# A change to a kernel

A Trainium2 kernel in raw Bass. Each change is traced through the code before it is run; then its result is given, and at the end why.

## The inputs

From the reference program:

~~~python
D_MODEL = 2048
BATCH = 1
SEQ = 256
DEPTH = 1
GRID_W = 64
CTX_LEN = 256
D_MIX = D_MODEL
D_ATTN = D_MIX // 2
D_RWKV = D_MIX - D_ATTN
HEAD_DIM = 64
N_HEADS_A = D_ATTN // HEAD_DIM
N_KV_HEADS = 4
GQA_GROUP = N_HEADS_A // N_KV_HEADS
WINDOW = 128
BLOCK = 128
BAND = BLOCK + 2 * WINDOW
ROPE_BASE = 10000.0
RWKV_HEAD = 64
N_HEADS_R = D_RWKV // RWKV_HEAD
D_DECAY_LORA = max(32, int(round(1.8 * D_RWKV ** 0.5 / 32)) * 32)
D_AAA_LORA = max(32, int(round(1.8 * D_RWKV ** 0.5 / 32)) * 32)
D_GATE_LORA = max(32, int(round(0.6 * D_RWKV ** 0.8 / 32)) * 32)
D_FF = -(-(8 * D_MODEL) // (3 * 256)) * 256
NORM_EPS = 1e-6
LNX_EPS = 64e-5
MASK_VALUE = -1e30
ATTN_SPLITS = (D_ATTN, N_KV_HEADS * HEAD_DIM, N_KV_HEADS * HEAD_DIM)
RWKV_SPLITS = (D_RWKV, D_RWKV, D_RWKV, D_DECAY_LORA, D_DECAY_LORA, D_AAA_LORA, D_AAA_LORA, D_GATE_LORA)
D_IN_ATTN = sum(ATTN_SPLITS)
D_IN_RWKV = sum(RWKV_SPLITS)
D_IN = D_IN_ATTN + D_IN_RWKV
F32 = jnp.float32
DEPTH_2 = 2
def setup_inputs(seed=0):
    out = dict(first_inputs(seed))
    for name, value in second_inputs(seed + 1).items():
        if name != "x":
            out[name + "_2"] = value
    return out
def setup_inputs(seed=0):
    import zlib
    import numpy as np
    out = dict(_drawn_inputs(seed))
    spreads = {}
    factors = {'attn_sink': 8.0,
     'k_a': 4.019,
     'lnx_g': 7.203,
     'lnx_b': 8.0,
     'norm_b_2': 8.0,
     'mem_norm_g_2': 8.0,
     'kv_norm_g_2': 8.0,
     'final_norm_g_2': 2.727}
    for name, (base, spread) in spreads.items():
        noise = np.random.default_rng([zlib.crc32(name.encode()), seed]).standard_normal(out[name].shape)
        drawn = base * np.exp(spread * noise) if base else spread * noise
        out[name] = jnp.asarray(drawn.astype(out[name].dtype))
    for name, factor in factors.items():
        out[name] = (out[name] * factor).astype(out[name].dtype)
    return out
~~~

## The kernel

This version passes the check below. Parts that the changes do not touch are left out, as marked.

~~~python
import itertools
from collections import Counter
from contextlib import ExitStack
import numpy as np
import concourse.bass as bass
from concourse import mybir
F32 = mybir.dt.float32
F32R = mybir.dt.float32r
ALU = mybir.AluOpType
ACT = mybir.ActivationFunctionType
AX = mybir.AxisListType
MUL, ADD, SUB, MAX = ALU.mult, ALU.add, ALU.subtract, ALU.max
T = 256
NRAW = 6
NW = 4
AHEAD = 3
NEG = -1e30
# ... lines 18 to 25 stand in the diff
    + ["silu_s", "silu_v", "part_s", "ada_end", "mod_v"]
    + ["sq_s", "sum_mm", "mean_v", "root_s", "rms_v"]
# ... lines 28 to 34 left out
    + ["mh_mm", "mh_s", "mh_v", "rh_mm", "rh_s", "rh_v", "rh_g", "dh_mm", "dh_s", "dh_v"]
)
# ... lines 37 to 51 stand in the diff
        names += [*itertools.islice(modulation, before), ("w_k", 0, kg)]
    for name, nts, beside in BESIDE:
        for w in [(name, nt, kg) for nt in nts for kg in range(4)]:
            names += [w, *itertools.islice(modulation, beside)]
# ... lines 56 to 60 left out
    add("w_out", range(4, 8))
    def in_turns(name_a, a, name_b, b):
        names.extend(t for kg in range(4) for t in ((name_a, a, kg), (name_b, b, kg)))
    for k0, k1 in ((0, 4), (4, 8), (8, 11)):
# ... lines 65 to 72 stand in the diff
    for h in range(1, 4):
        add("w_in_a", [24 + h, 28 + h])
    for p in range(4):
        add("w_in_a", [p, 4 + p, 8 + 2 * p, 16 + 2 * p, 9 + 2 * p, 17 + 2 * p])
    def begun(name):
# ... lines 78 to 84 left out
    for p in range(8):
        add("w_in_b", [p, 8 + p, 16 + p])
        add("w_kv", [p, 16 + p, 32 + p, 8 + p, 24 + p, 40 + p])
        add("w_in_b", [24 + p])
# ... lines 89 to 95 stand in the diff
TILES = weight_stream()
GATE = next(t.j for t in TILES if t.name == "w_out")
RWKV_DONE = 4
def run_all(*gens):
    live = list(gens)
    while live:
        for g in list(live):
            for _ in range(g[1]):
                if next(g[0], "end") == "end":
                    live.remove(g)
                    break
# ... lines 107 to 114 left out
def rest(g):
    for _ in g:
        pass
# ... lines 118 to 123 left out
def limited(g, n):
    for _ in range(n):
        if next(g, "end") == "end":
            return
        yield
def chain(*gens):
    for g in gens:
        yield from g
# ... lines 132 to 148 left out
class Program:
    own_sem = None
    end_sem = None
    def __init__(self, mem, io, out, sems, table, e=None):
        self.A, self.io, self.out, self.sems, self.table = mem.__getitem__, io, out, sems, table
        self.e, self.live = (e, True) if e is not None else (Silent(), False)
        self.seen, self.count, self.i, self.split, self.gate, self.g = {}, Counter(), 0, 0, GATE, 0
# ... lines 156 to 158 left out
    def sig(self, name, key, by=1):
        self.count[name] += by
        if self.live:
            assert self.table[name, key] == self.count[name], (name, key)
        else:
            assert (name, key) not in self.table, (name, key)
            self.table[name, key] = self.count[name]
        return self.sems[name]
    def wait_ge(self, name, key):
        if not self.live:
            return
        v = self.table[name, key]
        if v > self.seen.get(name, 0):
            self.seen[name] = v
            self.e.wait_ge(self.sems[name], v)
    def own(self):
        return self.sig(self.own_sem, self.count[self.own_sem])
    def wait_own(self):
        if self.count[self.own_sem]:
            self.wait_ge(self.own_sem, self.count[self.own_sem] - 1)
# ... lines 179 to 187 left out
    def bank(self, b, name, key):
        pass
# ... lines 190 to 195 left out
    def cst(self, name, n):
        o = COLS[name]
        return self.cs[:, o:o + n]
    def names(self):
        A = self.A
# ... lines 201 to 204 left out
        self.xt, self.mix, self.mod, self.sc, self.sc16 = A("x"), A("mix"), A("mod"), A("sc"), A("sc16")
        self.gs, self.cols, self.phc = A("gs"), A("cols"), A("phc")
# ... lines 207 to 212 left out
        wk = A("work")
        self.work4 = [wk[:, 1024 * i:1024 * i + 1024].rearrange("p (c n) -> p c n", c=4) for i in range(7)]
# ... lines 215 to 220 stand in the diff
        self.gd = wk[:, 7168:7680].rearrange("p (c n) -> p c n", c=2)
        self.kT, self.qT, self.rT = A("xk"), A("hb_q"), A("hb_r")
        self.ts, self.ts_rem = self.cst("ts", 56), A("tsr")
# ... lines 224 to 228 left out
        self.parts = [wk[:, 7168 + 256 * i:7424 + 256 * i] for i in range(2)]
# ... lines 230 to 256 left out
        self.cos2, self.sin2 = self.phc[:, 0:256], self.phc[:, 256:512]
    def schedule(self):
# ... lines 259 to 267 stand in the diff
        both = [(fb, 0, "B", 128 * fb, "both", 0) for fb in range(2)]
        xonly = self.xonly
# ... lines 270 to 285 stand in the diff
        run_all((dense, 1), (limited(attention, 20), 1), (self.key_norms(), 1))
        self.rwkv_lora()
# ... lines 288 to 296 left out
        self.f2 = self.fence()
        self.reload_x()
# ... lines 299 to 310 stand in the diff
                rest(self.gemm("ffn2", n, range(k0, k1), self.halved("B", "HB"), "v2",
                               lambda j, n=n, part=part: self.ev_x(j, n, 5, 4 if part == 2 else None), kbase=k0))
# ... lines 313 to 328 left out
        self.norm_in_place(1, 7)
        self.end()
# ... lines 331 to 339 stand in the diff
    def squares(self, r):
        yield from range(6)
    def next_tile(self, name, nt, kg):
        i = self.i
        self.i += 1
        t = TILES[i]
        assert (t.name, t.nt, t.kg) == (name, nt, kg), (t.name, t.nt, t.kg, name, nt, kg)
        self.split_ahead(i)
        return t
# ... lines 349 to 353 left out
    def split_tile(self, t):
        pass
    def raw_of(self, t):
# ... lines 357 to 377 stand in the diff
        return 6 if R < 2 else 2 + R % 2 if R < 10 else 7
# ... lines 379 to 389 stand in the diff
        pool = 2 if self.ada_active else 4
        self.g = -(-self.g // nb) * nb
        job = Job((name, nt, kbase), [(self.g + b) % pool for b in range(nb)], outs[0][2][0] == "W")
        self.g += nb
        for b, at in enumerate(job.banks):
            self.bank(at, "ev_" + frees[0], (job.key, b if frees[1:] else 0))
        begun = set()
        kgs = list(kgs)
        for at, kg in enumerate(kgs):
# ... lines 399 to 416 left out
        for lay in range(2):
# ... lines 418 to 420 left out
    def dense(self):
        self.ada_active = True
        last = []
# ... lines 424 to 445 left out
    normed = attn = no_steps
# ... lines 447 to 514 left out
        for _ in range(2):
# ... lines 516 to 519 left out
        for _ in adv:
# ... lines 521 to 561 left out
        self.gate = len(TILES)
# ... lines 563 to 584 left out
        for i, _ in enumerate(g):
# ... lines 586 to 615 left out
    def pipeline(self, groups, ratio, normed, later=iter(())):
        heads = None
        for tiles, after in groups:
# ... lines 619 to 627 left out
    def pipeline_tight(self, groups):
        before = None
        for tiles, after in groups:
            def part(ts):
# ... lines 632 to 639 left out
            before = after([m for m, _ in made])
# ... lines 641 to 697 left out
        for _ in range(2):
# ... lines 699 to 718 left out
class Tensor(Program):
# ... lines 720 to 723 left out
    def bank(self, b, name, key):
        if b in self.leaves:
            self.wait_ge(*self.leaves[b])
        self.leaves[b] = (name, key)
# ... lines 728 to 734 left out
    def squares(self, r):
        yield
        self.bank(6, "mean_v", r)
        for q in range(4):
            self.wait_ge("sq_s", (r, q))
            for c in range(4):
                m = self.e.matmul(self.X(2)[:, 0:T], self.ones, self.work4[q][:, c, :], start=(q == 0 and c == 0), stop=(q == 3 and c == 3))
            m.then_inc(self.sig("sum_mm", (r, q)), 1)
            yield
        yield
    def normed(self, k, r, dst):
        shift = k in SHIFTED
        for c in range(16):
            self.ready[dst, c] = ("n_lo_v" if shift or c % 2 == 0 else "n_lo_g", (k, c))
            yield
# ... lines 750 to 758 stand in the diff
            k = 4 * t.kg + g
            m = self.e.matmul(self.G(b)[32 * g:32 * g + 32, 0:256], self.sc16[:, 32 * k:32 * k + 32], raw[:, g, :],
                              start=(t.kg == 0), stop=(t.kg == 3), skip_group_check=True)
        m.then_inc(self.sig("ada_mm", t.a), 1)
    def ada_sum(self, nt):
        self.wait_ge("part_s", nt)
        part = self.part(nt)
        for fb in range(2):
            m = self.e.matmul(self.G(self.ada_bank(nt))[:, 256 + 2 * fb:258 + 2 * fb], part[:, 128 * fb:128 * fb + 128], self.cst("sel", 2),
                              start=True, stop=True, skip_group_check=True)
        m.then_inc(self.sig("ada_end", nt), 1)
    def products(self, t, job, outs, w, kg, begun, final):
        hi, lo = (v.rearrange("p (c n) -> p c n", c=4) for v in self.hi_lo(t))
        self.wait_ge("hi", t.n)
        self.wait_ge("lo_g" if t.n % 2 else "lo_v", t.n)
        for kc in range(4):
            for n, (bi, off, kind, c0, acts, tb) in enumerate(outs):
# ... lines 776 to 778 left out
                if acts == "both":
                    self.wait_ge(*self.ready["HA", k])
                    self.wait_ge(*self.ready["HB", k])
# ... lines 782 to 869 left out
    def key_norms(self):
        squares = self.A("sq2")
# ... lines 872 to 881 left out
    def key_scales(self):
        squares = self.A("sq")
# ... lines 884 to 1179 left out
        at = lambda m: self.ring[m % len(self.ring)]
# ... lines 1181 to 1213 left out
class Scalar(Program):
    own_sem, end_sem = "own_s", "end_s"
    def act(self, out, in_, func, **kw):
        return self.e.activation(out, in_, func, **kw)
# ... lines 1218 to 1226 left out
    def squares(self, r):
        src = (self.m32, self.mix[:, 0:16, :], self.xt)[r]
        for q in range(4):
            if r:
                self.wait_ge(("ld_ctx", "ld_x")[r - 1], 3)
                self.wait_ge("sum_mm", (r - 1, q))
            else:
                self.wait_ge(f"ld_mem{q}", 0)
            self.act(self.work4[q], src[:, 4 * q:4 * q + 4, :], ACT.Square).then_inc(self.sig("sq_s", (r, q)), 1)
            yield
        yield
        self.root(r)
        yield
# ... lines 1240 to 1242 left out
    def normed(self, k, r, dst):
        hi = self.acts[dst][0]
        if k == 6:
            self.wait_fence(self.f6)
        for c in range(16):
            self.wait_ge("n_tmp", (k, c))
            if c == 0 and dst in self.used:
                self.wait_ge("mm", self.used[dst])
            tmp = self.norm_tm(k, c)[0]
            if k in SHIFTED:
                a = self.act(hi[:, c, :], tmp, ACT.Identity, bias=self.shift(k)[:, c:c + 1])
            else:
                a = self.act(hi[:, c, :], tmp, ACT.Copy)
# ... lines 1256 to 1265 stand in the diff
        self.wait_ge(f"raw{t.j % NRAW}", t.j)
        if t.n >= NW:
            self.wait_ge("mm", t.n - NW)
        if t.j >= GATE:
            self.wait_fence(self.f1)
        self.act(hi, self.raw_of(t), ACT.Copy).then_inc(self.sig("hi", t.n), 1)
    def ev_mem(self, job, m):
        self.wait_ge("mm", job.n)
# ... lines 1274 to 1279 left out
    def ev_shift2(self, job, dst, c, f):
        self.wait_ge("mm", job.n)
        self.wait_ge("gain_v", "ts")
        for fb in range(2):
            self.act(dst[:, c + fb, :], self.G(job.banks[fb]), ACT.Copy,
                     scale=self.ts_rem[:, f + fb:f + fb + 1]).then_inc(self.sig("own_part", (job.key, fb)), 1)
    def rope_raw(self, R, bank, off, w, scale, key):
        if R >= 4:
            self.wait_ge("rope_v", (R - 4, "add"))
        self.act(self.tm[R % 4], self.G(bank)[:, off:off + w], ACT.Copy, scale=scale).then_inc(self.sig("ev_s", key), 1)
    def ev_kA(self, job):
        self.wait_ge("mm", job.n)
# ... lines 1292 to 1295 left out
    def ev_vA(self, job):
        self.wait_ge("mm", job.n)
# ... lines 1298 to 1300 left out
    def ev_q(self, job, n):
        self.wait_ge("mm", job.n)
# ... lines 1303 to 1305 left out
    def ev_r(self, job, n):
        self.wait_ge("mm", job.n)
        self.wait_fence(self.hb_free)
        for fb in range(2):
            f = 2 * n + fb
            self.act(self.rT[:, f, :], self.G(job.banks[0])[:, 256 * fb:256 * fb + 256], ACT.Copy,
# ... lines 1312 to 1318 stand in the diff
        for fb in range(2):
            self.wait_ge("ev_v", (job.key, fb - 1))
            self.act(self.gd[:, fb, :], self.gd[:, fb, :], ACT.Tanh, scale=0.5).then_inc(self.sig("own_part", (job.key, "t", fb)), 1)
    def attn(self):
# ... lines 1323 to 1329 left out
        def soft(j):
            c, p, k = j // 2, self.pbuf[j % 2], 8 * (j % 8)
            self.wait_ge("at_v", (j, "nm"))
            for half in range(2):
                self.act(p[:, half, :], p[:, half, :], ACT.Exp, bias=self.cols[:, k + 2 + half:k + 3 + half],
                         accum_out=self.cols[:, k + 4 + half:k + 5 + half]).then_inc(self.sig("at_s", (j, half, "e")), 1)
# ... lines 1336 to 1344 left out
        def result(j):
            c, qb = divmod(j, 2)
            if qb:
                self.wait_ge("at_mm", (j, "o"))
                self.act(self.mix[:, c, :], self.X(3)[:, 0:256], ACT.Copy).then_inc(self.sig("at_s", (c, "out")), 1)
# ... lines 1350 to 1362 left out
                context(j + 2)
            yield
# ... lines 1365 to 1370 stand in the diff
        self.wait_ge("rope_v", (9, "add"))
        for i, (dst, name) in enumerate((("rwc", "rwkv_c"), ("wup", "w_up"), ("w0r", "w0"))):
# ... lines 1373 to 1378 stand in the diff
        self.act(to_b[:, 0], b[:, 0, :, ::-1], ACT.Tanh).then_inc(self.sig("kk_s", "lora1"), 1)
        self.act(to_f[:, 1], f[:, 1], ACT.Copy).then_inc(self.sig("kk_s", "lora2"), 1)
# ... lines 1381 to 1383 left out
    def key_norms(self):
        self.wait_fence(self.hb_free)
        for c in range(8):
            if c >= 2:
                self.wait_ge("kk_mm", c - 2)
            self.act(self.A("sq2")[:, c % 2, :], self.kT[:, c, :], ACT.Square, scale=self.cst("k_k", 8)[:, c:c + 1]).then_inc(self.sig("kk_s", ("sq", c)), 1)
# ... lines 1390 to 1396 left out
    def key_scales(self):
        inverse = self.A("inv")
        self.wait_ge("mm", self.used["HA"])
        for c in range(8):
            self.wait_ge("kk_v", "rc")
            self.act(self.A("sq")[:, c, :].rearrange("p (b h n) -> p b h n", b=4, h=2),
                     inverse[:, :, c, :].unsqueeze(3).to_broadcast([128, 4, 2, 64]), ACT.Copy).then_inc(self.sig("kk_s", ("wide", c)), 1)
# ... lines 1404 to 1412 left out
    def bonus_a(self, c, k):
# ... lines 1414 to 1416 left out
        for d in range(2):
            at = 32 + 8 * d + c
            self.act(self.th[:, c % 2, d, :], self.ps[:, k + d, 0:256], ACT.Tanh, bias=self.cols[:, at:at + 1],
                     scale=0.5).then_inc(self.sig("out_s", (c, "th" if d else "th0")), 1)
# ... lines 1421 to 1423 left out
        self.act(rk, rk, ACT.Identity, scale=self.cols[:, 16 + c:17 + c], bias=self.cols[:, 24 + c:25 + c]).then_inc(self.sig("out_s", (c, "rk1")), 1)
# ... lines 1425 to 1435 left out
        self.act(lw, lw, ACT.Tanh, scale=0.5).then_inc(self.sig("pre_s", (n, "lw0")), 1)
        self.wait_ge("pre_s", (n, "lw0"))
        self.act(lw, lw, ACT.Identity, scale=-0.5 * DECAY, bias=self.A("hk")[:, 16:17]).then_inc(self.sig("pre_s", (n, "lw")), 1)
# ... lines 1439 to 1444 left out
        self.act(t, t, ACT.Tanh, scale=0.5).then_inc(self.sig("pre_s", (n, "t")), 1)
# ... lines 1446 to 1496 left out
    def split_mix(self, key, dst, c, n, src):
# ... lines 1498 to 1501 left out
        else:
            for last in self.used_before.values():
                self.wait_ge("mm", last)
            b = key[0] == "w_out_b"
            if key[1] >= 4:
                self.wait_ge("mh_v", (7 if b else 3, "mix"))
            elif b:
                self.wait_ge("dh_v", (4 * key[1] + 3, "mix"))
            else:
                self.wait_ge("rh_g", 2 * key[1] + 1)
        self.act(self.acts[dst][0][:, c:c + n, :], self.mix[:, src:src + n, :], ACT.Copy).then_inc(self.sig("sp_hi", key), 1)
# ... lines 1513 to 1518 stand in the diff
        if n >= 3:
# ... lines 1520 to 1524 left out
    def glu_gate(self, job, j):
# ... lines 1526 to 1528 left out
        self.wait_ge("mm", job.n)
        self.act(s[:, 2:4, :], self.low(job), ACT.Copy).then_inc(self.sig("glu_s", (j, "a")), 1)
        self.wait_ge("ev_v", (job.key, 0))
        self.act(s[:, 0:2, :], s[:, 2:4, :], ACT.Tanh, scale=0.5).then_inc(self.sig("glu_s", (j, "th")), 1)
    def swiglu(self, job, j, pos):
        s = self.work4[j % 4]
        self.wait_ge("mm", job.n)
# ... lines 1536 to 1538 left out
        if "HB" in self.used:
            self.wait_ge("mm", self.used["HB"])
        self.act(self.acts["HB"][0][:, pos:pos + 2, :], s[:, 2:4, :], ACT.Copy).then_inc(self.sig("glu_hi", j), 1)
# ... lines 1542 to 1549 left out
        at = 8 * lay + n
# ... lines 1551 to 1553 left out
    def finish_on(self, kind, job, m):
        dst = self.ring[m % len(self.ring)]
# ... lines 1556 to 1562 left out
        else:
            for c in range(2):
                R = self.ropes + c
# ... lines 1566 to 1569 left out
    def mem_head(self, h, mk, mv, mq, mg, ch):
# ... lines 1571 to 1580 left out
        for qb in range(2):
            pq = p[:, 256 * qb:256 * qb + 256]
            self.act(pq, pq, ACT.Exp, bias=self.cols[:, k + 2 + qb:k + 3 + qb], scale=1.0 / 16,
                     accum_out=self.cols[:, k + 4 + qb:k + 5 + qb]).then_inc(self.sig("mh_s", (h, qb, "e")), 1)
# ... lines 1585 to 1609 left out
    def dil_head(self, ms, c, h, last):
        for qb in range(2):
# ... lines 1612 to 1616 left out
            self.act(p, p, ACT.Exp, bias=self.cols[:, k + 1:k + 2], scale=128 ** -0.5,
                     accum_out=self.cols[:, k + 2:k + 3]).then_inc(self.sig("dh_s", (u, "e")), 1)
# ... lines 1619 to 1628 left out
class Vector(Program):
    own_sem, end_sem = "own_v", "end_v"
    def tt(self, out, a, b, op):
        return self.e.tensor_tensor(out, a, b, op)
    def stt(self, *a):
        return self.e.scalar_tensor_tensor(*a)
# ... lines 1635 to 1649 left out
    def squares(self, r):
        yield from range(5)
        self.inverse_root(r, self.X(2), (r, 3))
        yield
# ... lines 1654 to 1661 left out
    def normed(self, k, r, dst):
        gain = {0: self.cst("mem_g", 16), 1: self.gs[:, 16:32], 2: self.gs[:, 0:16], 3: self.gs[:, 0:16], 4: self.cst("norm_a", 16),
                5: self.cst("norm_b", 16), 6: self.cst("kv_g", 16)}[k]
        src = {0: self.m32, 1: self.mix}.get(k, self.xt)
        if k == 3:
            self.wait_ge("mod_v", 39)
            self.stt(self.gs[:, 0:16], self.mods[:, 4, 0, :], 1.0, self.cst("norm2", 16), ADD, MUL).then_inc(self.sig("gain_v", "g2"), 1)
            self.wait_ge("gain_v", "g2")
        if k == 1 or k == 2:
            self.wait_ge("gain_v", "g1")
        self.wait_ge("rms_v", r)
        for c in range(16):
            tmp, later = self.norm_tm(k, c)
            if c >= later:
                self.wait_ge("n_hi", (k, c - later))
                self.wait_lo(k, c - later)
            elif k == 6:
                self.wait_ge("n_lo_v", (5, 14))
                self.wait_ge("n_lo_g", (5, 15))
            if k > 2:
                self.wait_x(c)
            self.stt(tmp, src[:, c, :], gain[:, c:c + 1], self.rst[r % 2], MUL, MUL).then_inc(self.sig("n_tmp", (k, c)), 1)
            if c:
                self.norm_lo(k, dst, c - 1)
            yield
        self.norm_lo(k, dst, 15)
        yield
    def norm_lo(self, k, dst, c):
        tmp, hi, lo = self.norm_tm(k, c)[0], self.acts[dst][0][:, c, :].bitcast(F32), self.acts[dst][1][:, c, :]
        if k in SHIFTED:
            self.wait_ge("n_hi", (k, c))
            self.stt(lo, tmp, self.shift(k)[:, c:c + 1], hi, ADD, SUB).then_inc(self.sig("n_lo_v", (k, c)), 1)
        elif c % 2 == 0:
            self.wait_ge("n_hi", (k, c))
            self.tt(lo, tmp, hi, SUB).then_inc(self.sig("n_lo_v", (k, c)), 1)
    def wait_lo(self, k, c):
        self.wait_ge("n_lo_v" if k in SHIFTED or c % 2 == 0 else "n_lo_g", (k, c))
# ... lines 1699 to 1706 stand in the diff
        b = self.cst("ada_b", 96)[:, 2 * nt:2 * nt + 2].unsqueeze(2).to_broadcast([128, 2, 2])
        self.wait_ge("ada_end", nt)
        self.tt(dst, src, b, ADD).then_inc(self.sig("mod_v", nt), 1)
    def split_tile(self, t):
        if t.n % 2 == 0:
            hi, lo = self.hi_lo(t)
            self.wait_ge(f"raw{t.j % NRAW}", t.j)
            self.wait_ge("hi", t.n)
            self.tt(lo, self.raw_of(t), hi.bitcast(F32), SUB).then_inc(self.sig("lo_v", t.n), 1)
    def modulation(self):
        self.wait_ge("mod_v", 15)
        for t, at in ((0, 0), (1, 16)):
            self.stt(self.gs[:, at:at + 16], self.mods[:, 1, t, :], 1.0, self.cst("norm1", 16), ADD, MUL).then_inc(
# ... lines 1720 to 1737 left out
    def rope_rest(self, R, dst, sin):
        raw = self.tm[R % 4]
# ... lines 1740 to 1764 left out
    def attn(self):
        negative = self.gs[:, 16:32]
        def scores(j):
            c, qb = divmod(j, 2)
            p, k = self.pbuf[j % 2], 8 * (j % 8)
            mx, nm, es = self.cols[:, k:k + 2], self.cols[:, k + 2:k + 4], self.cols[:, k + 6:k + 8]
# ... lines 1771 to 1805 left out
    def rwkv_begin(self):
        cols = self.cols
# ... lines 1808 to 2000 left out
        for fb, part, key in parts:
# ... lines 2002 to 2035 left out
        dst = self.ring[m % len(self.ring)]
# ... lines 2037 to 2060 left out
        mx, nm, rs = (self.cols[:, k + i:k + i + 1] for i in range(3))
        self.e.tensor_reduce(mx, p, AX.X, MAX).then_inc(self.sig(name, (*of, "mx")), 1)
# ... lines 2063 to 2073 left out
        mx, nm, rs = (self.cols[:, k + 2 * i:k + 2 * i + 2] for i in range(3))
# ... lines 2075 to 2133 left out
class Gpsimd(Program):
    own_sem, end_sem = "own_g", "end_g"
    def tt(self, out, a, b, op):
        return self.e.tensor_tensor(out, a, b, op)
    def normed(self, k, r, dst):
        if k not in SHIFTED:
            hi, lo = self.acts[dst]
            for c in range(16):
                if c % 2:
                    self.wait_ge("n_hi", (k, c))
                    self.tt(lo[:, c, :], self.norm_tm(k, c)[0], hi[:, c, :].bitcast(F32), SUB).then_inc(self.sig("n_lo_g", (k, c)), 1)
                yield
            yield
    def split_tile(self, t):
        if t.n % 2:
            hi, lo = self.hi_lo(t)
# ... lines 2150 to 2168 left out
    def split_mix(self, key, dst, c, n, src):
        if not (key[0] in ("w_out_a", "w_out_b") and key[1] % 2 == 0):
            hi, lo = (v[:, c:c + n, :] for v in self.acts[dst])
# ... lines 2172 to 2176 left out
    def swiglu(self, job, j, pos):
        hi, lo = (v[:, pos:pos + 2, :] for v in self.acts["HB"])
        self.wait_ge("glu_hi", j)
        self.tt(lo, self.work4[j % 4][:, 2:4, :], hi.bitcast(F32), SUB).then_inc(self.sig("glu_lo", j), 1)
    def rotate(self, R, job, m):
        self.wait_ge("ld_ret", 0)
        if (self.ring_name, m - len(self.ring)) in self.freed:
            self.wait_ge(*self.freed[self.ring_name, m - len(self.ring)])
        dst = self.ring[m % len(self.ring)]
# ... lines 2186 to 2196 left out
class Sync(Program):
    def schedule(self):
        A, io = self.A, self.io
        self.e.dma_start(self.cs[:, 0:NCONST], io["consts"]).then_inc(self.sig("ld_const", 0, 16), 16)
        for q in range(4):
            self.e.dma_start(self.m32[:, 4 * q:4 * q + 4, :], io["memT"][:, 4 * q:4 * q + 4, :]).then_inc(self.sig(f"ld_mem{q}", 0, 16), 16)
        quarters = {start + 4 * q: (dst, src, name, q) for start, dst, src, name in
                    ((20, self.mix[:, 0:16, :], "ctxT", "ld_ctx"), (52, self.xt, "xT", "ld_x")) for q in range(4)}
        for t in TILES:
# ... lines 2206 to 2211 stand in the diff
                for end in ("end_mm", "end_s", "end_v", "end_g"):
                    self.wait_ge(end, RWKV_DONE)
# ... lines 2214 to 2220 stand in the diff
            src = io[t.name][t.nt, t.kg] if t.kind != "tail" else io[t.name][t.kg]
            self.e.dma_start(self.raw_of(t), src.rearrange("p c n -> p (c n)")).then_inc(self.sig(f"raw{t.j % NRAW}", t.j, 16), 16)
# ... lines 2223 to 2237 left out
def memory(nc, base):
    m = {}
    def at(name, off, shape, dt=F32):
        m[name] = nc.alloc_sbuf_tensor_at(name, [128, *shape], dt, offset=base + off)[:]
    K = 1024
# ... lines 2243 to 2245 left out
    x, hbh, hbl, hah, hal, mx = 56 * K, 72 * K, 88 * K, 104 * K, 120 * K, 136 * K
# ... lines 2247 to 2258 left out
    at("tsr", c + 5152, [28])
    at("cols", c + 5280, [64])
# ... lines 2261 to 2266 stand in the diff
    c += 6144
    at("work", c, [7680])
# ... lines 2269 to 2274 stand in the diff
    at("hb_q", hbh + 8192, [8, T])
    for i, n in enumerate(("X1", "BT1", "Xt1", "btok1", "ktok1", "AKA1", "ar1", "vtok1", "T1", "R", "U", "Z", "Pinv", "lw")):
        at(n, 4 * i * K, [1024])
# ... lines 2278 to 2289 left out
    at("sq", hal, [8, 512])
    at("sq2", mx + 8 * K, [2, 512])
# ... lines 2292 to 2298 stand in the diff
    at("ob", hbl + 8192, [2, 512])
    assert wk + 7680 * 4 + base <= 229344, wk + 7680 * 4 + base
    return m
def bass_program(nc, io, out):
    with ExitStack() as ctx:
        sems = {n: ctx.enter_context(nc.semaphore(n)) for n in SEMAPHORES}
        base = -(-nc.sbuf_base // 32) * 32
        mem = memory(nc, base)
        mem["ps"] = ctx.enter_context(nc.psum_tensor("ps", [128, 8, 512], F32))[:]
        table = {}
        for kind in (Sync, Tensor, Vector, Scalar, Gpsimd):
            kind(mem, io, out, sems, table).schedule()
        block = ctx.enter_context(nc.Block())
        block.sync(lambda e: Sync(mem, io, out, sems, table, e).schedule())
        block.tensor(lambda e: Tensor(mem, io, out, sems, table, e).schedule())
        block.vector(lambda e: Vector(mem, io, out, sems, table, e).schedule())
        block.scalar(lambda e: Scalar(mem, io, out, sems, table, e).schedule())
        block.gpsimd(lambda e: Gpsimd(mem, io, out, sems, table, e).schedule())
def tables():
# ... lines 2318 to 2348 left out
    parts = []
# ... lines 2350 to 2356 left out
    parts = [(i // (2 * n) == j // (2 * n)) & (i // n % 2 == 1) & (j // n % 2 == 0) for n in (1, 2, 4, 8, 16, 32)]
# ... lines 2358 to 2362 left out
def tiled(w, width=256):
    k, n = w.shape
    return np.ascontiguousarray(w.reshape(k // 512, 4, 128, n // width, width).transpose(3, 0, 2, 1, 4))
def kernel(**inputs):
# ... lines 2367 to 2371 left out
    w_in, w_out = g["w_in"][0], g["w_out"][0]
    wq = w_in[:, 0:1024].reshape(2048, 16, 64)[:, heads].reshape(2048, 1024)
# ... lines 2374 to 2379 left out
    val = dict(sel=tab["sel"], ident=tab["ident"], ones=tab["ones"], blk=tab["blk"], rot32=tab["rot32"], rot128=tab["rot128"], c=cc,
               ada_b=columns(g["ada_b"][0]), norm1=columns(g["norm1_g"][0]), norm2=columns(g["norm2_g"][0]),
               final1=columns(g["final_norm_g"]), norm_a=columns(g["norm_a_2"][0]), norm_b=columns(g["norm_b_2"][0]),
               mem_g=columns(g["mem_norm_g_2"]), kv_g=columns(g["kv_norm_g_2"]), final2=columns(g["final_norm_g_2"]),
               ts=np.concatenate(tsc, 1), a0=np.concatenate([columns(g["a0"][0, d]) for d in range(2)], 1),
# ... lines 2385 to 2394 stand in the diff
        w_in_b=tiled(g["w_in_b_2"][0]), w_out_b=tiled(g["w_out_b_2"][0]), mem0=tiled(g["w_mem_kv_2"][0]),
        mem1=tiled(g["w_mem_kv_2"][1]), w_kv=tiled(g["w_kv_2"]), w_up=g["w_up"][0].reshape(128, 1024),
        a_up=g["a_up"][0].reshape(128, 1024), w0=np.repeat(g["w0"][0], 64, axis=0), g_up=g["g_up"][0], attn_c=tab["attn_c"], ret_c=tab["ret_c"],
        decay=tab["decay"], dil_c=tab["dil_c"], rwkv_c=tab["rwkv_c"])
    nc = _bacc.Bacc("TRN2", target_bir_lowering=False, num_devices=1)
    io, feed = {}, {}
    for name, a in arrays.items():
        a = np.ascontiguousarray(a)
        feed[f"in_{name}"] = a
        io[name] = nc.dram_tensor(f"in_{name}", a.shape, mybir.dt.from_np(a.dtype), kind="ExternalInput").ap()
    io["mem_keep"] = nc.dram_tensor("mem_keep", (2, 8, 128, 512), F32, kind="Internal").ap()
    io["x_keep"] = nc.dram_tensor("x_keep", (128, 16, T), F32, kind="Internal").ap()
# ... lines 2407 to 2411 left out
~~~

## The check

Each version is built for the chip and then run in the instruction-level simulator with its race detector on. The run must end, and the outputs must be finite and agree with the reference within bounds. A version can fail by a data race, a semaphore race, a deadlock, NaN or inf, wrong values, a read of memory that it has not written, or a refusal by the build. The simulator fills memory that was never written with NaN and refuses most reads of bytes that still belong to an earlier tile.

## Change 1, to the kernel above

~~~diff
--- before.py
+++ after.py
@@ -18,8 +18,8 @@
 DECAY = float(np.exp(-0.5))
 SEMAPHORES = (
     [f"raw{i}" for i in range(NRAW)]
-    + ["hi", "lo_v", "lo_g", "mm", "ada_mm"]
-    + [f"ld_mem{i}" for i in range(4)] + ["ld_const", "ld_ctx", "ld_x", "ld_attn", "ld_rwkv", "ld_gup", "ld_x2", "ld_ret", "ld_x3", "ld_dil"]
+    + ["hi", "lo_v", "lo_g", "mm", "ada_mm", "ada_v"]
+    + [f"ld_mem{i}" for i in range(4)] + ["ld_const", "ld_c", "ld_ctx", "ld_x", "ld_attn", "ld_rwkv", "ld_gup", "ld_x2", "ld_ret", "ld_x3", "ld_dil"]
     + ["ld_dec0", "ld_dec1", "st_x", "st_out"]
     + [f"spill{i}" for i in range(6)] + [f"recall{i}" for i in range(4)]
     + ["own_s", "own_v", "own_g", "end_mm", "end_s", "end_v", "end_g"]
@@ -37,15 +37,19 @@
 class Tile:
     def __init__(self, j, name, nt, kg, w, kind, n, a):
         self.j, self.name, self.nt, self.kg, self.w, self.kind, self.n, self.a = j, name, nt, kg, w, kind, n, a
+BY_PE = range(0, 16, 2)
+MODULATION = [0, 2, 4, 1, 6, 3, 8, 5, 10, 7, 12, 9, 14, 11, 13, 15, *range(16, 48)]
+BESIDE_MEM = (1, 1, 1, 2)
+BESIDE_NORM = (1, 1, 1, 1)
+BESIDE = (("w_k", range(1, 4), 2), ("w_v", range(4), 2), ("w_wa", range(1), 1), ("w_ka", range(1), 1), ("w_va", range(1), 1), ("w_q", range(1), 2))
+BESIDE_FFN = (0, 5, 5, 5, 5, 5, 5, 2)
 EARLY = (4, 5, 0, 1, 2)
-BESIDE_NORM = (3, 3, 3, 3)
-BESIDE = (("w_k", range(1, 4), 3), ("w_v", range(4), 2), ("w_wa", range(1), 2), ("w_ka", range(1), 2), ("w_va", range(1), 2), ("w_q", range(1), 2))
 def weight_stream():
     names = []
-    modulation = iter([("ada", nt, kg) for nt in range(48) for kg in range(4)])
-    names.extend(itertools.islice(modulation, 16))
-    for w in [(f"mem{lay}", n, kg) for lay in range(2) for n in range(8) for kg in range(4)]:
-        names += [w, next(modulation)]
+    modulation = iter([("ada", BY_PE.index(nt), kg) if nt in BY_PE else ("adaT", nt, kg) for nt in MODULATION for kg in range(4)])
+    names.extend(itertools.islice(modulation, 4))
+    for i, w in enumerate((f"mem{lay}", n, kg) for lay in range(2) for n in range(8) for kg in range(4)):
+        names += [w, *itertools.islice(modulation, BESIDE_MEM[i % 4] if i < 48 else 1)]
     def add(name, nts, kgs=range(4)):
         names.extend((name, nt, kg) for nt in nts for kg in kgs)
     for kg, before in enumerate(BESIDE_NORM):
@@ -65,8 +69,9 @@
         if k0 == 0:
             in_turns("ffn1", 0, "ffn3", 0)
         for j in range(max(1, 2 * k0), 2 * k1):
-            add("ffn1", [j])
-            add("ffn3", [j])
+            beside = itertools.islice(modulation, BESIDE_FFN[j] if k0 == 0 else 0)
+            for w in [(name, j, kg) for name in ("ffn1", "ffn3") for kg in range(4)]:
+                names += [w, *itertools.islice(beside, 1)]
         for n in range(8):
             add("ffn2", [n], range(k0, k1))
     in_turns("w_in_a", 24, "w_in_a", 28)
@@ -89,7 +94,7 @@
     begun("w_out_b")
     out, n, a = [], 0, 0
     for j, (name, nt, kg) in enumerate(names):
-        kind = {"ada": "raw", "w_gd": "tail"}.get(name, "split")
+        kind = {"ada": "raw", "adaT": "raw", "w_gd": "tail"}.get(name, "split")
         out.append(Tile(j, name, nt, kg, 160 if name == "w_gd" else 256, kind, n, a))
         n, a = n + (kind != "raw"), a + (kind == "raw")
     return out
@@ -215,6 +220,8 @@
         self.spill = [wk[:, 4096 + 512 * i:4608 + 512 * i] for i in range(6)]
         self.mods = self.mod.rearrange("p (s c t) -> p s t c", s=6, t=2)
         self.vT = A("vT")
+        self.silu_in = [self.mix[:, 16:24, :].rearrange("p c n -> p (c n)"), A("c1")]
+        self.silu_half = [A("ch"), self.mix[:, 0:8, :].rearrange("p c n -> p (c n)")]
         self.kA = wk[:, 4096:5120].rearrange("p (c n) -> p c n", c=2)
         self.vA = wk[:, 5120:6144].rearrange("p (b n) -> p b n", b=4)
         self.wdad = wk[:, 6144:7168].rearrange("p (c n) -> p c n", c=2)
@@ -259,9 +266,11 @@
         self.begin()
         modulation, memory = self.ada_all(), self.memory_kv()
         rest(self.squares(0))
-        run_all((self.normed(0, 0, "HB"), 2), (limited(modulation, 16), 1))
+        run_all((self.normed(0, 0, "HB"), 5), (limited(modulation, 4), 1))
         for r in (None, 1, 2):
-            run_all((limited(memory, 16), 1), (limited(modulation, 16), 1), (self.squares(r) if r else iter(()), 1))
+            if not r:
+                self.silu(0)
+            run_all((self.after(limited(memory, 16), modulation, BESIDE_MEM), 1), (self.squares(r) if r else iter(()), 1))
         self.modulation()
         run_all((memory, 1), (limited(modulation, 16), 1), (self.normed(2, 2, "HA"), 1))
         self.token_shift_gains()
@@ -270,16 +279,17 @@
         key_value = [self.gemm("w_k", n, range(4), both, "v2", lambda j, n=n: self.ev_shift2(j, self.kT, 2 * n, 8 + 2 * n)) for n in range(4)]
         key_value += [self.gemm("w_v", n, range(4), both, "v2", lambda j, n=n: self.ev_shift2(j, self.vT, 2 * n, 16 + 2 * n)) for n in range(4)]
         begun = [limited(g, n) for before in BESIDE_NORM for g, n in ((modulation, before), (key_value[0], 1))]
-        run_all((self.normed(1, 1, "HB"), 1), (chain(*begun), 1))
+        run_all((self.normed(1, 1, "HB"), 2), (chain(*begun), 1))
         token_major = [(a, 256 * tb, "A", 0, ("HA", "HB")[a], tb) for a in range(2) for tb in range(2)]
         lora_and_kv = [self.gemm("w_wa", 0, range(4), both, "v2", self.ev_lora),
                        self.gemm("w_ka", 0, range(4), both, "s2", self.ev_kA),
                        self.gemm("w_va", 0, range(4), token_major, "s2", self.ev_vA)]
-        run_all((chain(*key_value[:4]), 1), (limited(modulation, 36), 3))
-        run_all((chain(*key_value[4:], *lora_and_kv), 1), (limited(modulation, 56), 2))
+        run_all((chain(*key_value[:4]), 1), (limited(modulation, 24), 2))
+        run_all((chain(*key_value[4:]), 1), (limited(modulation, 32), 2))
+        run_all((chain(*lora_and_kv), 1), (limited(modulation, 12), 1))
         self.hb_free = self.fence()
         dense = self.dense()
-        run_all((limited(dense, 4), 1), (modulation, 2))
+        run_all((limited(dense, 4), 1), (limited(modulation, 8), 2))
         rest(limited(dense, 1))
         attention = self.attn()
         run_all((limited(dense, 12), 1), (limited(attention, 12), 1))
@@ -299,12 +309,13 @@
         for g in outs:
             rest(g)
         self.root_of_sums(3)
+        self.silu(1)
         for part, (k0, k1) in enumerate(((0, 4), (4, 8), (8, 11))):
             for j in range(2 * k0, 2 * k1):
                 gate = self.gemm("ffn1", j, range(4), self.halved("B", "HA"), "v", lambda g, j=j: self.glu_gate(g, j))
                 value = self.gemm("ffn3", j, range(4), self.halved("B", "HA"), "v", lambda g, j=j, k0=k0: self.swiglu(g, j, 2 * (j - 2 * k0)))
                 if j:
-                    rest(chain(gate, value))
+                    run_all((chain(gate, value), 1), (limited(modulation, BESIDE_FFN[j] if part == 0 else 0), 1))
                 else:
                     self.beside(self.normed(3, 3, "HA"), gate, value)
             for n in range(8):
@@ -331,9 +342,34 @@
     xonly = [(0, 256 * fb, "B", 128 * fb, "HA", 0) for fb in range(2)]
     def shift(self, k):
         return {1: self.mods[:, 0, 1, :], 2: self.mods[:, 0, 0, :], 3: self.mods[:, 3, 0, :]}[k]
+    def after(self, g, other, counts):
+        counts = itertools.cycle(counts)
+        for _ in g:
+            rest(limited(other, next(counts)))
+            yield
     def ada_all(self):
-        for nt in range(48):
-            yield from self.ada(nt)
+        before = None
+        for i, nt in enumerate(MODULATION):
+            for kg in range(4):
+                if nt in BY_PE:
+                    t = self.next_tile("ada", BY_PE.index(nt), kg)
+                    self.ada_tile(t)
+                else:
+                    t = self.next_tile("adaT", nt, kg)
+                    self.ada_rows(t, i)
+                if before and kg == 0:
+                    self.ada_part(*before)
+                if before and kg == 2:
+                    self.ada_sum(before[0])
+                    before = None
+                if kg == 3:
+                    if nt in BY_PE:
+                        before = (nt, t.a)
+                    else:
+                        self.ada_columns(nt, i)
+                yield
+    def row_sums(self, i):
+        return self.cols[:, 8 * (i % 4):8 * (i % 4) + 8].rearrange("p (k f t) -> p k f t", k=2, f=2)
     def ev_lora(self, job):
         self.spills_done()
         self.ev_shift2(job, self.wdad, 0, 24)
@@ -357,21 +393,10 @@
         return self.A("raw")[:, t.j % NRAW, 0:4 * t.w]
     def hi_lo(self, t):
         return self.A("wh")[:, t.n % NW, 0:4 * t.w], self.A("wl")[:, t.n % NW, 0:4 * t.w]
-    def ada(self, nt):
-        for kg in range(4):
-            self.ada_tile(self.next_tile("ada", nt, kg))
-            if nt not in (0, 16) and kg == 0:
-                self.ada_part(nt - 1)
-            if nt not in (0, 16) and kg == 2:
-                self.ada_sum(nt - 1)
-            if nt in (15, 47) and kg == 3:
-                self.ada_part(nt)
-                self.ada_sum(nt)
-            yield
     def part(self, nt):
-        return self.parts[nt % 2]
+        return self.parts[nt // 2 % 2]
     def ada_bank(self, nt):
-        return (4, 5, 7)[nt % 3]
+        return (4, 5, 7)[nt // 2 % 3]
     def norm_tm(self, k, c):
         return (self.tm[2 * k - 2 + c % 2], 2) if k in (1, 2) else (self.tm[c % 4], 4)
     def rope_bank(self, R):
@@ -379,11 +404,17 @@
     def rope_out(self, R):
         at = T * (R % 2) if R >= 10 else 0
         return self.G(self.rope_bank(R))[:, at:at + T]
+    def silu(self, again):
+        pass
     def ada_tile(self, t):
         pass
-    def ada_part(self, nt):
+    def ada_part(self, nt, last):
         pass
     def ada_sum(self, nt):
+        pass
+    def ada_rows(self, t, i):
+        pass
+    def ada_columns(self, nt, i):
         pass
     def gemm(self, name, nt, kgs, outs, frees, ev, w=256, kbase=0):
         nb = 1 + max(o[0] for o in outs)
@@ -750,9 +781,10 @@
         yield
     def ada_tile(self, t):
         raw = self.raw_of(t).rearrange("p (c n) -> p c n", c=4)
-        b = self.ada_bank(t.nt)
+        nt = BY_PE[t.nt]
+        b = self.ada_bank(nt)
         if t.kg == 0:
-            self.bank(b, "mod_v", t.nt)
+            self.bank(b, "mod_v", nt)
         self.wait_ge("silu_v", "sc16")
         self.wait_ge(f"raw{t.j % NRAW}", t.j)
         for g in range(4):
@@ -1256,10 +1288,16 @@
             a.then_inc(self.sig("n_hi", (k, c)), 1)
             yield
         yield
-    def ada_part(self, nt):
-        if nt >= 2:
-            self.wait_ge("ada_end", nt - 2)
-        self.wait_ge("ada_mm", 4 * nt + 3)
+    def silu(self, again):
+        for t in range(1 if again else 2):
+            self.wait_ge("ld_c", t + 2 * again)
+            if t:
+                self.wait_ge("silu_v", ("rows", 0))
+            self.act(self.silu_half[again], self.silu_in[t], ACT.Tanh, scale=0.5).then_inc(self.sig("silu_s", ("rows", t + 2 * again)), 1)
+    def ada_part(self, nt, last):
+        if nt >= 4:
+            self.wait_ge("ada_end", nt - 4)
+        self.wait_ge("ada_mm", last)
         self.act(self.part(nt), self.G(self.ada_bank(nt))[:, 0:256], ACT.Copy).then_inc(self.sig("part_s", nt), 1)
     def split_tile(self, t):
         hi, lo = self.hi_lo(t)
@@ -1312,7 +1350,7 @@
                      scale=self.ts_rem[:, f:f + 1]).then_inc(self.sig("own_part", (job.key, fb)), 1)
     def ev_gd(self, job):
         self.wait_ge("mm", job.n)
-        self.wait_ge("ada_end", 47)
+        self.wait_ge("ada_end", BY_PE[-1])
         for fb in range(2):
             self.act(self.gd[:, fb, :], self.G(job.banks[0])[:, 256 * fb:256 * fb + 256], ACT.Copy,
                      scale=self.ts_rem[:, 26 + fb:27 + fb]).then_inc(self.sig("own_part", (job.key, fb)), 1)
@@ -1365,6 +1403,7 @@
         result(15)
         yield
     def rwkv_load(self):
+        self.wait_ge("mod_v", 39)
         self.e.dma_start(self.A("aup"), self.io["a_up"]).then_inc(self.sig("ld_rwkv", 0, 16), 16)
         self.wait_ge("at_mm", (15, "o"))
         self.wait_ge("at_v", (15, "mask"))
@@ -1373,6 +1412,7 @@
             self.e.dma_start(self.A(dst), self.io[name]).then_inc(self.sig("ld_rwkv", i + 1, 16), 16)
     def rwkv_lora(self):
         self.wait_ge("ev_v", (("w_wa", 0, 0), 1))
+        self.wait_ge("mod_v", 39)
         f, b = (self.wdad[h].rearrange("p l (o n) -> p l o n", o=2) for h in HALF)
         to_f, to_b = (self.A("lora")[h].rearrange("p l (o n) -> p l o n", o=2) for h in HALF)
         self.act(to_f[:, 0], f[:, 0], ACT.Tanh).then_inc(self.sig("kk_s", "lora0"), 1)
@@ -1513,6 +1553,7 @@
     def reload_x(self):
         self.wait_fence(self.f2)
         self.e.dma_start(self.xt, self.io["xT"]).then_inc(self.sig("ld_x2", 0, 16), 16)
+        self.e.dma_start(self.silu_in[0], self.io["c_rows"][0]).then_inc(self.sig("ld_c", 2, 16), 16)
     def ev_x(self, job, n, gate, r):
         if r is None:
             return
@@ -1699,8 +1740,33 @@
     def wait_x(self, c):
         if c in self.xdone:
             self.wait_ge(*self.xdone[c])
-    def ada_tile(self, t):
-        pass
+    def silu(self, again):
+        for t in range(1 if again else 2):
+            x = self.silu_in[t]
+            self.wait_ge("silu_s", ("rows", t + 2 * again))
+            self.stt(x, self.silu_half[again], 1.0, x, ADD, MUL).then_inc(self.sig("silu_v", ("rows", t + 2 * again)), 1)
+    def ada_rows(self, t, i):
+        f, k = divmod(t.kg, 2)
+        raw, x = self.raw_of(t), self.silu_in[0]
+        self.wait_ge(f"raw{t.j % NRAW}", t.j)
+        if t.nt < 16:
+            self.wait_ge("silu_v", ("rows", 1))
+            self.e.scalar_tensor_tensor(self.silu_half[0][:, 0:1024], raw, 0.5, self.silu_in[1][:, 1024 * k:1024 * k + 1024], MUL, MUL,
+                                        accum_out=self.row_sums(i)[:, k, f, 1:2]).then_inc(self.own(), 1)
+            self.wait_own()
+        self.wait_ge("silu_v", ("rows", 2 if t.nt >= 40 else 0))
+        self.e.scalar_tensor_tensor(raw, raw, 0.5, x[:, 1024 * k:1024 * k + 1024], MUL, MUL,
+                                    accum_out=self.row_sums(i)[:, k, f, 0:1]).then_inc(self.sig("ada_v", t.a), 1)
+        self.last_row = t.a
+    def ada_columns(self, nt, i):
+        n = 2 if nt < 16 else 1
+        r = self.row_sums(i)[:, :, :, 0:n]
+        dst = self.mod[:, 4 * nt:4 * nt + 4].rearrange("p (f t) -> p f t", t=2)[:, :, 0:n]
+        b = self.cst("ada_b", 96)[:, 2 * nt:2 * nt + 2].unsqueeze(2).to_broadcast([128, 2, n])
+        self.wait_ge("ada_v", self.last_row)
+        self.tt(dst, r[:, 0], r[:, 1], ADD).then_inc(self.own(), 1)
+        self.wait_own()
+        self.tt(dst, dst, b, ADD).then_inc(self.sig("mod_v", nt), 1)
     def ada_sum(self, nt):
         dst = self.mod[:, 4 * nt:4 * nt + 4].rearrange("p (f t) -> p f t", t=2)
         src = self.G(self.ada_bank(nt))[:, 256:260].rearrange("p (f t) -> p f t", t=2)
@@ -2206,6 +2272,9 @@
             if t.j in quarters:
                 dst, src, name, q = quarters[t.j]
                 self.e.dma_start(dst[:, 4 * q:4 * q + 4, :], io[src][:, 4 * q:4 * q + 4, :]).then_inc(self.sig(name, q, 16), 16)
+            if t.j == 6:
+                for i in range(2):
+                    self.e.dma_start(self.silu_in[i], io["c_rows"][i]).then_inc(self.sig("ld_c", i, 16), 16)
             if t.j == 146:
                 self.e.dma_start(self.phc[:, 0:1024], io["attn_c"]).then_inc(self.sig("ld_attn", 0, 16), 16)
             if t.j == GATE:
@@ -2214,7 +2283,7 @@
             if t.j >= NRAW:
                 old = TILES[t.j - NRAW]
                 if old.kind == "raw":
-                    self.wait_ge("ada_mm", old.a)
+                    self.wait_ge("ada_mm" if old.name == "ada" else "ada_v", old.a)
                 else:
                     self.wait_ge("hi", old.n)
                     self.wait_ge("lo_g" if old.n % 2 else "lo_v", old.n)
@@ -2261,6 +2330,7 @@
     c += 5664
     at("phc", c, [1536])
     at("rwc", c, [704])
+    at("sc16", c + 4096, [512])
     c += 6144
     at("rst", c, [2, T])
     at("tm", c + 2048, [4, T])
@@ -2269,6 +2339,8 @@
     at("vT", c, [8, 512])
     wk = c
     at("kk", hah, [8, 512])
+    at("c1", hah, [2048])
+    at("ch", hah + 8 * K, [2048])
     at("hal32", hal, [4096])
     at("hbl32", hbl, [4096])
     at("hb_r", hbh, [8, T])
@@ -2292,7 +2364,6 @@
     at("inv", c - 6144, [4, 8, 2])
     at("gate0", mx + 20 * K, [4, T])
     at("gate1", c - 6144, [4, T])
-    at("sc16", mx + 22 * K, [512])
     at("gup", wk + 16384, [1024])
     at("gup2", wk + 20480, [1024])
     at("mu", hbh + 8192, [2048])
@@ -2385,10 +2456,13 @@
                k_k=columns(g["k_k"][0]), k_a=columns(g["k_a"][0]), r_k=columns(g["r_k"][0]), lnx_g=columns(g["lnx_g"][0]),
                lnx_b=columns(g["lnx_b"][0]), sink=np.broadcast_to(g["attn_sink"][0][heads][None, :], (128, 16)))
     fmaj = lambda a: np.ascontiguousarray(a.T.reshape(16, 128, T).transpose(1, 0, 2))
+    ada_w = g["ada_w"][0]
+    ada_t = ada_w.T.reshape(48, 2, 128, 2, 4, 256).transpose(0, 1, 3, 2, 4, 5).reshape(48, 4, 128, 4, 256)
+    c_rows = np.stack([np.broadcast_to(v, (128, 2048)) for v in (g["c"][0], g["c_ctx"])])
     gd = w_in[:, 4864:5024].reshape(4, 4, 128, 160).transpose(0, 2, 1, 3)
     arrays = dict(
         consts=np.concatenate([val[n] for n in COLS], 1), xT=fmaj(g["x"][0]), ctxT=fmaj(g["ctx"][0]), memT=fmaj(g["mem_2"][0]),
-        ada=tiled(g["ada_w"][0]), w_q=tiled(wq), w_ka=tiled(w_in[:, 1024:1280]), w_va=tiled(w_in[:, 1280:1536]),
+        ada=tiled(np.concatenate([ada_w[:, 256 * nt:256 * nt + 256] for nt in BY_PE], 1)), adaT=ada_t, c_rows=c_rows, w_q=tiled(wq), w_ka=tiled(w_in[:, 1024:1280]), w_va=tiled(w_in[:, 1280:1536]),
         w_r=tiled(w_in[:, 1536:2560]), w_k=tiled(w_in[:, 2560:3584]), w_v=tiled(w_in[:, 3584:4608]),
         w_wa=tiled(w_in[:, 4608:4864]), w_gd=gd, w_out=tiled(wo), ffn1=tiled(g["ffn_w1"][0]), ffn3=tiled(g["ffn_w3"][0]),
         ffn2=tiled(g["ffn_w2"][0]), w_in_a=tiled(g["w_in_a_2"][0]), w_out_a=tiled(g["w_out_a_2"][0]),
~~~

### Trace

1. The diff in order, without judgement.
- `SEMAPHORES`: adds `ada_v` and `ld_c`.
- Stream tables: `BY_PE`, `MODULATION`, `BESIDE_MEM`, `BESIDE_FFN`; the ada tiles split into `ada` (PE) and `adaT` (Vector), and 32 of them move into the FFN.
- `names`: `silu_in[0]` = mix chunks 16:24, `silu_in[1]` = `c1`, `silu_half` = `ch` and mix chunks 0:8.
- `schedule`: new ratios, `silu(0)`, `silu(1)`, modulation beside `ffn1`/`ffn3`.
- `ada_all`, `row_sums` (in `cols` 0..31), `part` and `ada_bank` now go by `nt // 2`.
- Tensor: `BY_PE[t.nt]`. Scalar: `silu`, `ada_part`, two waits on `mod_v` 39, a DMA in `reload_x`.
- Vector: `silu`, `ada_rows`, `ada_columns`.
- Sync: two `c_rows` DMAs at `t.j == 6`; refill waits on `ada_v`.
- Memory: `sc16` to phc+4096 bytes, `c1`, `ch`. Host: `ada`, `adaT`, `c_rows`.

2. Does the stream match the schedule? First 4 ada tiles. Memory: i = 0..47 is 12 groups of 1+1+1+2 = 60, then 16. The norm gives 4, `w_k` 12·2 = 24, `w_v` 16·2 = 32, the three lora/kv gemms 12, `w_q` 4·2 = 8. The sum is 160 = 40 blocks, nt 0..39. The FFN takes 5·6+2 = 32, nt 40..47; total 192. The schedule draws 4; 3·20 = 60; 16; 4; 24; 32; 12; 8; then 32. In one FFN trip, j = 1, `run_all` alternates a weight tile and an ada tile five times and then three weight tiles; `islice(beside, 1)` writes the same order. For j = 7, two. Closed.

3. Is a block left half done at a pause? After 64 tiles, index 15 is nt 15, odd, so `ada_columns(15)` runs at kg 3. nt 14 is at index 13, and its sum came at kg 2 of index 14 (nt 13). At 160, nt 39 is odd and 38 was summed at its kg 2. At 192, nt 47 is odd. `modulation` therefore finds `mod_v` 15 last. Since `mod_v` is raised by Vector alone in program order and each result depends on waits before it, the count follows. Closed.

4. Refill of raw slots. An `ada` tile is released by `ada_mm`, an `adaT` tile by `ada_v`, which the last in-place instruction on `raw` raises. For nt < 16 the first read of `raw` writes into `silu_half[0]`, then `wait_own` waits on `count - 1`, the increment just made, before `raw` is overwritten. The wait between these two Vector instructions is there. `ada_columns` waits on `ada_v` and then on its own increment between the two adds. Closed.

5. `silu_half[0][:, 0:1024]` as scratch: its last true reader is `silu` t = 1 on Vector, and the scratch write waits on `("rows", 1)`. `c1` and `ch` fill `hah` 0..16K; nt < 16 ends with tile 64, before `normed(2, 2, "HA")`, whose first Scalar write follows `n_tmp` from Vector. Closed as far as printed.

6. Can `part` and the banks be overtaken? nt 0, 2, 4 use parts 0, 1, 0; `ada_part` waits on `ada_end` of nt-4. Banks 4, 5, 7 turn by nt//2 and `self.bank` waits on the earlier `mod_v`. The move of `sc16` into phc columns 1024..1535 avoids `attn_c`, which fills 0:1024, and avoids `rwc` (704 columns). Other names placed there are left out, so that stays open.

7. `ld_c` in the first phase. Sync does, with nothing between:
`for i in range(2): self.e.dma_start(self.silu_in[i], io["c_rows"][i]).then_inc(self.sig("ld_c", i, 16), 16)`.
Table values are 16 and 32. Scalar runs `self.wait_ge("ld_c", t + 2 * again)`: for t = 0 it waits for 16 and then reads `silu_in[0]`. Can the second DMA help reach 16? The Trainium skill's page "DMA: Bandwidth & Descriptors" says each of up to 16 engines posts its own +1 and that, with two DMAs in flight on one semaphore, a wait for the first can pass before it has landed. Here 10 increments of DMA 0 and 6 of DMA 1 make 16. Does a Sync wait separate the two? None is printed in the `for i` loop. Does Scalar reach t = 0 only after both? Its earlier waits are on `raw*`, `ld_mem*`, `mm` and the like, none of which covers DMA 1. The code around it keeps to the rule: `ld_mem{q}` has a name for each quarter that is waited on alone, while `ld_ctx` and `ld_x` are waited on in `squares` at key 3, the full 64. So the wait for 16 can be met by different increments. This one does not close.

8. `ld_c` in the second phase. `reload_x` on Scalar does `self.sig("ld_c", 2, 16)`. `sig` uses `self.count[name]`, and `__init__` makes a fresh `Counter()` for each Program. Sync's counts are 16 and 32, but Scalar's own count for `ld_c` begins at 0, so `table["ld_c", 2]` is 16, not 48. In `silu(1)`, `wait_ge("ld_c", 2)` compares 16 with `seen`, which is 32 from `silu(0)`, and emits no wait. The Tanh on `silu_in[0]`, and Vector's `stt` behind it, then have no edge from the DMA that writes mix chunks 16:24. Does another wait cover it? `ld_x2` is a different DMA, and the same page says DMAs on one queue are not ordered. This is a second fault, a data race, later in the kernel.

9. `silu_half[1]` over mix 0:8: the w_out splits read it earlier. Their lo results feed matmuls, and those feed `root_of_sums(3)` on Scalar before `silu(1)`; its body is left out, so the order is probable rather than shown. The `mod_v` 39 waits in `rwkv_load` and `rwkv_lora` cover the last reads of `silu_in[0]` in the first phase.

10. Operands: `scalar_tensor_tensor` has two SBUF tensors, a float immediate and an `accum_out` in `cols`, all starting at partition 0. `c_rows` DMAs have 128 partitions and 2048 elements on both sides. No refusal is seen.

11. Weighing. Two faults stand. The first met is the wait on `ld_c` ≥ 16 with two loads in flight on that semaphore: a semaphore race near tile 6, set by program order alone. The missing wait on the reloaded `c_rows` comes much later, before the FFN. A semaphore race is forecast as the first failure, with a data race as the alternative label.

Verdict before the run: it fails with a semaphore race (chance of passing: 4 in 100).

### Result

The version failed with a data race.

~~~text
RaceCondition: Single-core race (core 0)
READ(mix_55) without proper synchronization with prior op WRITE(mix_55) that updates ld_c to 48, but this READ only waited on ld_c >= 32. The prior op is SDMA packets on HWDGE queue of Activation (qActDynamicHW) engines 0,1,2,3,4,5,6,7,8,9,10,11,12,13,14,15 (#7 on engine 0).
Prior Instruction I-39444 : ACT DMACopy out=[dt.float32@mix_55_set+4096:[[6144, 128], [1, 2048]]] in=[dt.float32@in_c_rows_set:[[2048, 128], [1, 2048]]] queue=qActDynamicHW mode=Copy oob_is_err=True cce_op=AluOpType.bypass single_packet=False ant_dge_precooked=True  update:S[ld_c]+=16
Current Instruction I-39540 : ACT Activation out=[dt.float32@mix_55_set:[[6144, 128], [1, 2048]]] in=[dt.float32@mix_55_set+4096:[[6144, 128], [1, 2048]], 0, 0.5, 0] func=ActivationFunctionType.Tanh  update:S[silu_s]++1
~~~

## Trying a fix

Step 8 found this fault: the Tanh (I-39540) reads `mix_55` waiting only on `ld_c` >= 32, while the `reload_x` DMA (I-39444) raises it to 48. The reload needs its own semaphore, counted by Scalar alone. Step 7's wait for 16 should also count both early loads.

~~~diff
--- before.py
+++ after.py
@@ -20,5 +20,5 @@
     [f"raw{i}" for i in range(NRAW)]
     + ["hi", "lo_v", "lo_g", "mm", "ada_mm", "ada_v"]
-    + [f"ld_mem{i}" for i in range(4)] + ["ld_const", "ld_c", "ld_ctx", "ld_x", "ld_attn", "ld_rwkv", "ld_gup", "ld_x2", "ld_ret", "ld_x3", "ld_dil"]
+    + [f"ld_mem{i}" for i in range(4)] + ["ld_const", "ld_c", "ld_c2", "ld_ctx", "ld_x", "ld_attn", "ld_rwkv", "ld_gup", "ld_x2", "ld_ret", "ld_x3", "ld_dil"]
     + ["ld_dec0", "ld_dec1", "st_x", "st_out"]
     + [f"spill{i}" for i in range(6)] + [f"recall{i}" for i in range(4)]
@@ -1291,5 +1291,5 @@
     def silu(self, again):
         for t in range(1 if again else 2):
-            self.wait_ge("ld_c", t + 2 * again)
+            self.wait_ge(*(("ld_c2", 0) if again else ("ld_c", 1)))
             if t:
                 self.wait_ge("silu_v", ("rows", 0))
@@ -1554,5 +1554,5 @@
         self.wait_fence(self.f2)
         self.e.dma_start(self.xt, self.io["xT"]).then_inc(self.sig("ld_x2", 0, 16), 16)
-        self.e.dma_start(self.silu_in[0], self.io["c_rows"][0]).then_inc(self.sig("ld_c", 2, 16), 16)
+        self.e.dma_start(self.silu_in[0], self.io["c_rows"][0]).then_inc(self.sig("ld_c2", 0, 16), 16)
     def ev_x(self, job, n, gate, r):
         if r is None:
~~~

`ld_c2` starts at zero and only Scalar's DMA raises it, so key 0 is 16 and `silu(1)` really waits for it. `silu(0)` waits for 32, the sum of both Sync loads. One more semaphore is needed, and the length of the full list is not printed. Reuse of the mix chunks, the late writes of `mod` and left-out readers in the FFN may hide another fault, but the traced orders look sound. Chance of passing: 73 in 100.

The patched version passed the check.

The run confirms that the build takes the extra semaphore and that the FFN blocks of the modulation pass the check; it was not run on a chip. The patch cures the fault and keeps the whole change. The first Tanh of `silu(0)` now waits for both Sync loads. It is not proven that the check needs that half of the changed line.

## Why change 1 failed

The rule that decides the case comes from the printed `sig`, `wait_ge` and `Counter()`: a semaphore whose value is looked up by key should have one incrementing Program, because the recorded value counts that Program's increments alone. Before the change no `ld_c` existed, and `c_rows` was neither loaded nor reloaded, so these lines had nothing to order.

A chip lacks the ordering too: the Trainium skill's DMA page lets only the full completion count show that data landed. The instructions between may give the load time to land, which is luck (not run).

The trace in hindsight. Step 8 traced the reported fault exactly. The forecast failed at step 11, which ranked the `ld_c` >= 16 wait of step 7 first and called it "set by program order alone". It took for granted step 7's claim that none of Scalar's earlier waits covers the second load. The body of `split_ahead` is left out, and it may already have made Scalar wait on `raw0` for tile 6, which Sync issues after both loads, so that claim is not shown. The failing run went past that wait and reported only the later read. The run does not say why that wait was not reported. If no earlier wait covers both loads, the DMA page's warning is a chip hazard for the failing version (not run), but one that depends on timing; the patched version waits for both loads. The missing wait of step 8 is missing on every schedule.

Step 3 misplaces blocks. In `MODULATION`, nt 14 is index 12, and its sum comes at kg 2 of index 13 (nt 11). nt 38 is not in `BY_PE`, which is `range(0, 16, 2)`, so it is never summed by `ada_sum`; `ada_columns` finishes it. The conclusion that no block is left half done stands.

To carry over. When a new increment of an existing semaphore comes from another engine's Program, check whether the recorded wait value is counted per Program. If it is, the value can fall below what the waiter has already seen, and the wait disappears.
